# A change to a kernel

A Trainium2 kernel in raw Bass. Each change is traced through the code before it is run; then its result is given, and at the end why.

## The inputs

From the reference program:

~~~python
D_MODEL = 1024
BATCH = 1
SEQ = 256
DEPTH = 2
GRID_W = 64
CTX_LEN = 256
N_EVEN = (DEPTH + 1) // 2
N_ODD = DEPTH // 2
EPS = 1e-6
ROPE_HEAD_DIM = 64
ROPE_FREQS = ROPE_HEAD_DIM // 4
ROPE_BASE = 10000.0
SC_WIDTH = D_MODEL // 2
DA_HEADS = 4
DA_HEAD_DIM = ROPE_HEAD_DIM
DA_V_DIM = 2 * DA_HEAD_DIM
DA_QK_WIDTH = DA_HEADS * 2 * DA_HEAD_DIM
DA_WIDTH = DA_HEADS * DA_V_DIM
Q_BLOCK = 128
EVEN_SPLITS = (SC_WIDTH, 2 * SC_WIDTH, 3 * SC_WIDTH, 3 * SC_WIDTH + DA_QK_WIDTH, 3 * SC_WIDTH + 2 * DA_QK_WIDTH)
EVEN_IN = 3 * SC_WIDTH + 2 * DA_QK_WIDTH + DA_WIDTH
EVEN_OUT = SC_WIDTH + DA_WIDTH
POOL_WINDOWS = (2, 4, 8, 16)
POOL_RADII = tuple(w // 2 for w in POOL_WINDOWS)
POOL_GROUPS = 4
POOL_WIDTH = D_MODEL // 2
POOL_GROUP_DIM = POOL_WIDTH // POOL_GROUPS
RET_HEADS = 4
RET_QK_DIM = ROPE_HEAD_DIM
RET_V_DIM = 2 * RET_QK_DIM
RET_QK_WIDTH = RET_HEADS * RET_QK_DIM
RET_WIDTH = RET_HEADS * RET_V_DIM
RET_CHUNK = 128
ODD_OUT = POOL_WIDTH + RET_WIDTH
TOP_K = 4
def setup_inputs(seed=0):
    out = dict(first_inputs(seed))
    for name, value in second_inputs(seed + 1).items():
        if name != "x":
            out[name + "_2"] = value
    return out
def setup_inputs(seed=0):
    import zlib
    import numpy as np
    out = dict(_drawn_inputs(seed))
    spreads = {}
    factors = {'da_q_norm': 5.52,
     'da_k_norm': 4.811,
     'da_lq1': 7.666,
     'da_lk1': 8.0,
     'da_lq2': 6.449,
     'da_lk2': 8.0,
     'da_subln_g': 2.728,
     'pool_scale': 3.641,
     'ret_gn_g': 6.269,
     'ffn_conv_b': 8.0,
     'g_post_mix_2': 2.937,
     'attn_norm_w_2': 2.945,
     'hgrn_lb_2': 3.703,
     'hgrn_norm_w_2': 6.402,
     'g_post_ffn_2': 4.393,
     'b_router_2': 4.231,
     'b_gu_2': 8.0,
     'b_down_2': 8.0}
    for name, (base, spread) in spreads.items():
        noise = np.random.default_rng([zlib.crc32(name.encode()), seed]).standard_normal(out[name].shape)
        drawn = base * np.exp(spread * noise) if base else spread * noise
        out[name] = __import__('jax').numpy.asarray(drawn.astype(out[name].dtype))
    for name, factor in factors.items():
        out[name] = (out[name] * factor).astype(out[name].dtype)
    return out
~~~

## The kernel

This version passes the check below. Parts that the changes do not touch are left out, as marked.

~~~python
from contextlib import ExitStack
import numpy as np
import concourse.bass as bass
from concourse import mybir
ALU = mybir.AluOpType
ACT = mybir.ActivationFunctionType
AX = mybir.AxisListType
F32 = mybir.dt.float32
I32 = mybir.dt.int32
P = 128
D = 1024
DC = D // P
S = 256
T2 = 512
FFN = 2816
FC = FFN // P
EPS = 1e-6
LAM0 = 0.2
NE = 32
# ... lines 20 to 25 stand in the diff
HC = 32
VEC = [("cin", 16), ("c2", 8), ("mod_b0", 48), ("n1_0", 8), ("n2_0", 8), ("scw", 12), ("qg", 1), ("kg", 1),
       ("lq1", 1), ("lk1", 1), ("lq2", 1), ("lk2", 1), ("subln", 1), ("hlb", 8),
       ("mod_b1", 48), ("mod_b2", 48), ("n1_1", 8), ("n2_1", 8),
       ("pscale", 4), ("decf", 4), ("decb", 4), ("gng", 1),
       ("fcw_0", 66), ("fcw_1", 66), ("fcb_0", 22), ("fcb_1", 22),
       ("gpm", 8), ("gqm", 8), ("anw", 4), ("hnw", 4), ("gpf", 8), ("gqf", 8),
       ("bgu", 512), ("bdn", 256)]
TAB = [("ones", 256), ("eps", 1), ("ident", 128), ("bd64", 128), ("rot", 128), ("cos", 256), ("sin", 256),
       ("tri", 128), ("hmask", 128), ("rbase", 256), ("iota", 2 * CAP), ("bidx", MAXB + 1),
       ("hreset", 256), ("fold4", NE), ("fold", 64)]
LATE = [("lncnt", 512), ("invc", 1024)]
def offsets(spec):
    at, out = 0, {}
    for name, n in spec:
        out[name] = (at, n)
        at += n
    return out, at
VOFF, NV = offsets(VEC)
TOFF, NT = offsets(TAB)
VLATE, TLATE = VOFF["mod_b1"][0], TOFF["tri"][0]
def tables():
    t = {}
    p = np.arange(P)
    t["ident"] = np.eye(P)
    t["ones"] = np.ones((P, 2 * P))
# ... lines 52 to 74 left out
    t["iota"] = np.broadcast_to(np.arange(2 * CAP) % CAP, (P, 2 * CAP))
    t["bidx"] = np.broadcast_to(np.arange(MAXB + 1), (P, MAXB + 1))
# ... lines 77 to 80 left out
    return [np.ascontiguousarray(np.concatenate([np.asarray(t[n], np.float32).reshape(P, w) for n, w in spec], axis=1))
            for spec in (TAB, LATE)]
def program(nc, xin, vec, tab, late, brouter, mod_w, ev_w_in, ev_w_out, od_w_in, od_w_out, pool_w,
            ffn_w_up, ffn_w_down, w_ada, w_in2, w_out2, w_router, w_gu, w_down, out):
    with ExitStack() as ctx:
        def sb(name, shape, dt=F32):
# ... lines 87 to 96 stand in the diff
        modv = sb("modv", [P, 3, 48, 2])
        gsc = sb("gsc", [P, 6, DC, 2])
        cs = sb("cs", [P, DC, 32])
        sel = sb("sel", [P, 64])
        sm = sb("sm", [P, 128])
        brow = sb("brow", [1, NE])
        rows = sb("rows", [P, 2, 256])
        topi = sb("topi", [P, 8], mybir.dt.uint32)
        wr = sb("wr", [P, DC, NE])
        itab = rows.rearrange("p a b -> p (a b)")[:, 0:3 * (MAXB + 1)].bitcast(I32).rearrange("p (r b) -> p r b", r=3)
        bank = [ctx.enter_context(nc.psum_tensor(f"bank{i}", [P, 512], F32)) for i in range(8)]
        def V(name, a=0, b=None):
            at, n = VOFF[name]
            return vecs[:, at + a:at + (n if b is None else b)]
        def V1(name, i=0):
            return V(name, i, i + 1)
        def C(name, a=0, b=None):
            at, n = TOFF[name]
            return tabs[:, at + a:at + (n if b is None else b)]
        ident, ones, bd64, rotm = C("ident"), C("ones", 0, P), C("bd64"), C("rot")
        def late_row(i):
            return xT[:, i, S:T2]
# ... lines 119 to 131 left out
        w_full = [sem(f"w_full{i}") for i in range(RING)]
        w_used = sem("w_used")
        names = {}
        def G(name):
            if name not in names:
                names[name] = sem(name)
            return names[name]
# ... lines 139 to 142 left out
        places = []
        ring_now = [RING]
        ring_use = [[0, -1] for _ in range(RING)]
        def place():
            i = min(range(ring_now[0]), key=lambda i: ring_use[i][1])
            uses, last = ring_use[i]
            ring_use[i] = [uses + 1, len(places)]
            places.append((i, uses, last))
            return i, uses
        def full(eng, key):
            b, n = turn[key]
            eng.wait_ge(bank_full[b], n + 1)
            return bank[b]
# ... lines 156 to 158 left out
        def release(ins, key):
            ins.then_inc(bank_free[turn[key][0]], 1)
# ... lines 161 to 195 left out
        AM = [half(41), half(47)]
        ST = [[big[:, 21 + n // 4, P * (n % 4):P * (n % 4) + P] for n in range(8)],
# ... lines 198 to 200 left out
            q0 = 64 * (hs[0] % 2)
            return tiles[q0:q0 + 64, hs[0] // 2:hs[0] // 2 + len(hs), P * qt:P * qt + P]
        def a2_turned(c):
            return (0, 1, 2, 3) if c < 2 else (0, 1, 4, 5)
        def a2_stat(u):
# ... lines 206 to 215 stand in the diff
        GL = big[:, 6, :]
        LI = big[:, 7, :]
        SI = big[:, 8, :]
        AV = big[:, 9, :]
        AC = big[:, 10, :]
# ... lines 221 to 228 stand in the diff
        posn = big[:, 13, 0:64].rearrange("p (t e) -> p t e", t=2)
        gate = big[:, 13, 64:128].rearrange("p (t e) -> p t e", t=2)
        offt = big[:, 13, 128:128 + MAXB + 1]
        lg = big[:, 13, 192:256].rearrange("p (t e) -> p t e", t=2)
        lr = big[:, 13, 256:320].rearrange("p (t e) -> p t e", t=2)
        msk = big[:, 13, 320:384].rearrange("p (t e) -> p t e", t=2)
        cum = big[:, 13, 384:416]
# ... lines 236 to 244 stand in the diff
                for i in range(4)]
        WSUM = [wring[:, NARROW + 2 + i, :].rearrange("p (t k n) -> p t k n", t=4, k=4) for i in range(2)]
        PART = [[wring[:, NARROW + 4, 768 * i + S * x:768 * i + S * x + S] for x in range(3)] for i in range(2)]
        COUT = [tmp[:, 4:6, :], big[:, 22:24, :]]
        PRODUCTS = {}
        order = 0
        for i in range(NPAIR + 1):
            for name in (("first", "t4", "t2", "t1", "b21", "t3") if i == 0 else
                         ("first", "b22", "t2", "t1", "b21", "t3", "t4")):
# ... lines 254 to 257 left out
        def pair_banks(i, half):
            return [bank[4 * (i % 2) + x][:, 0:half] for x in range(4)]
        PAIR_SLOT = {}
        SUMMED = [(0, 5)] + [(1, part) for part in range(5)] + [(2, 1), (2, 2)]
        at_half = [wring[:, NARROW + i // 2, D * (i % 2):D * (i % 2) + D] for i in range(10)]
        MODW = at_half[0:3]
        LATEW, LATE_SUM = [wring[:, 9, 0:D], wring[:, 9, D:], wring[:, 10, 0:D]], [wring[:, 11, 0:D], wring[:, 11, D:]]
        ACC = [at_half[6:8], at_half[3:5], at_half[5:7], at_half[7:8], at_half[8:9], at_half[9:10],
# ... lines 266 to 272 left out
        MOE = {}
# ... lines 274 to 277 left out
        def _(pe):
            pending = [0]
            def mm(o, l, r, start, stop, inc=None):
                ins = pe.matmul(o, l, r, start=start, stop=stop, skip_group_check=True)
                if inc is not None:
                    ins.then_inc(inc, 1)
                elif pending[0]:
                    ins.then_inc(w_used, 1)
                    pending[0] -= 1
                return ins
            def claim(key, b=None):
                if b is None:
# ... lines 290 to 295 left out
                return bank[b], bank_full[b]
            def slot(src):
                stream.append(src)
                i, uses = place()
                pe.wait_ge(w_full[i], 16 * (uses + 1))
                return wring[:, i, :]
            def done():
                pending[0] += 1
            def stat(key, mat, srcs, waits):
                bk, fl = claim(key)
                for i, s in enumerate(srcs):
                    waits(i)
                    last = i == len(srcs) - 1
                    mm(bk[:, 0:s.shape[-1]], mat, s, i == 0, last, fl if last else None)
            def norm(n):
                T = NORM[n][2]
                stat(("stat", n), ones, [hT[:, c, 0:T] for c in range(DC)],
# ... lines 313 to 324 left out
            def modulation(m, part):
                w = (mod_w[0], mod_w[1], w_ada[0])[m].rearrange("(p t) n -> p t n", t=8)
                bk, fl = claim(("mr", m, part), 7)
                for s in range(4):
                    ws = slot((w[:, 2 * s:2 * s + 2, D * part:D * part + D], 2048)).rearrange("p (k n) -> p k n", k=2)
# ... lines 330 to 335 left out
            def reduce(m, part):
                i = SUMMED.index((m, part))
                ws = ACC[i]
# ... lines 339 to 354 left out
            def project(keys, src, n, T, wait=True, first=0, tok0=0):
                ws = slot(src).rearrange("p (k n) -> p k n", k=8)
# ... lines 357 to 364 left out
            def project_rows(tag, w, c0, n, tiles, cols=range(2)):
                for s in cols:
                    ws = slot(colsrc(w, c0 + 256 * s)).rearrange("p (k n) -> p k n", k=8)
# ... lines 368 to 374 left out
            def contract(tag, w, srcs, T, waits, behind=None, between=None):
                ng = (len(srcs) + 7) // 8
                for pair in range(4):
                    b2 = [claim((tag, 2 * pair + cc)) for cc in range(2)]
                    for g in range(ng):
                        k0, k1 = 8 * g, min(8 * g + 8, len(srcs))
                        ws = slot(colsrc(w, 256 * pair, 256, k0, k1)).rearrange("p (k n) -> p k n", n=256)
# ... lines 382 to 393 left out
            def ffn_seven(l, T):
                n, half = 1 + 2 * l, T // 2
                norm(n)
                own = {}
# ... lines 398 to 538 left out
            def fill(u, held):
                ws = held.rearrange("p (k n) -> p k n", k=8)
# ... lines 541 to 566 left out
            for h in range(4):
                stat(("os", h), ones, [hT[:, h, :]], lambda i: pe.wait_ge(G("o_squared"), h + 1))
# ... lines 569 to 617 left out
            ws = slot((pool_w[0].rearrange("g c d -> c g d"), 512))
# ... lines 619 to 658 left out
            def a_pv(pair):
# ... lines 660 to 663 left out
                for i in range(len(hs)):
                    for kt in range(qt + 1):
                        for u, (bk, fl) in zip(pair, bks):
                            h = A2[u][1][i]
                            q0 = 64 * (h % 2)
                            at = P * (i * (qt + 1) + kt)
# ... lines 670 to 678 left out
            def hgrn_in(h):
# ... lines 680 to 684 left out
                for g in range(4):
                    bk, fl = claim(("dl", h, g))
                    ns = [n for n in (g, g + 4) if n < 7]
                    for n in ns:
                        mm(bk[:, P * (n // 4):P * (n // 4) + P],
# ... lines 690 to 692 left out
            def hgrn_out(h):
# ... lines 694 to 696 left out
                for tt in range(2):
                    mm(bk[:, P * tt:P * tt + P], IR[tt][:, P * h:P * h + P], AM[h % 2][:, P * tt:P * tt + P],
                       tt == 0, False)
                for n in range(1, 8):
                    mm(bk[:, HC * n:HC * n + HC], ST[h % 2][n], QE[h][:, HC * n:HC * n + HC],
# ... lines 702 to 731 left out
            for h in range(4):
                stat(("or2", h), ones, [hT[:, 4 + h, 0:S]], lambda i: freed(pe, ("or", h)))
            contract("wo2", w_out2[0], CAT2, S, lambda k: pe.wait_ge(G("cat2"), k + 1))
            stat("post", ones, [hT[:, c, 0:S] for c in range(DC)], lambda c: freed(pe, ("wo2", c)))
# ... lines 736 to 738 left out
            for i in range(4):
                for q in range(4):
                    ins = mm(bk[NE * q:NE * q + NE, P * i:P * i + P], V("bgu")[:, 4 * q + i::16], ident, i == 0, i == 3)
            ins.then_inc(fl, 1)
            bk, fl = claim("bd")
            for i in range(2):
                for r in range(4):
                    ins = mm(bk[NE * r:NE * r + NE, P * i:P * i + P], V("bdn")[:, 2 * r + i::8], ident, i == 0, i == 1)
# ... lines 747 to 750 left out
            for k in range(DC):
                s = k % 4
                hwait(5, k)
                mm(bk[NE * s:NE * s + NE, 0:S], wr[:, k, :], hT[:, k, 0:S], k < 4, k >= 4, fl if k == DC - 1 else None)
            freed(pe, "lp")
            for tt in range(2):
                bk, fl = claim(("lg", tt))
                mm(bk[:, 0:NE], LP[:, P * tt:P * tt + P], C("fold4"), True, False)
                mm(bk[:, 0:NE], ones[0:1, :], brow[0:1, :], False, True, fl)
            def turn_h2(tt):
                for g in range(2):
                    bk, fl = claim(("h2", tt, g), 6 + g)
                    for i in range(4):
                        ins = pe.transpose(bk[:, P * i:P * i + P], hT[:, 4 * g + i, P * tt:P * tt + P], ident)
# ... lines 765 to 768 left out
            for tt in range(2):
                bk, fl = claim(("rank", tt))
                mm(bk[:, 0:NE], C("tri"), msk[:, tt, :], True, tt == 0, fl if tt == 0 else None)
                if tt:
                    mm(bk[:, 0:NE], ones, msk[:, 0, :], False, True, fl)
            bk, fl = claim("count")
            for tt in range(2):
                mm(bk[:, 0:NE], ones, msk[:, tt, :], tt == 0, tt == 1, fl if tt else None)
# ... lines 777 to 783 stand in the diff
                for r in range(4):
                    ins = mm(bk[NE * r:NE * r + NE, P * tt:P * tt + P], gate[:, tt, :], ident, tt == 0, tt == 1)
            ins.then_inc(fl, 1)
            base = len(stream)
# ... lines 788 to 796 stand in the diff
                if inc is not None:
                    ins.then_inc(inc, 1)
            def halves(bk, i):
                return bk[CAP * i:CAP * i + CAP, :]
            def kchunk(x, k):
                at = P * (k % 4) + CAP * (k // 4)
                return x[:, at:at + CAP]
            def gather(sels, inc):
                pe.wait_ge(G("m_sel"), sels)
# ... lines 806 to 812 stand in the diff
                    ins = pe.transpose(dst[:, P * c:P * c + P], src[:, P * c:P * c + P], ident)
                ins.then_inc(inc, 1)
            def turn_act(hf):
                for c in (2 * hf, 2 * hf + 1):
                    at = 256 * (c // 2) + c % 2
                    ins = pe.transpose(bank[6 + c // 2][:, P * c:P * c + P], AV[:, at:at + 255:2], ident)
                    if c % 2:
                        ins.then_inc(G("m_at"), 1)
            def token_ids(sels, inc):
                pe.wait_ge(G("m_sel"), sels)
                for tt in range(2):
                    xmm(bank[7][0:1, 0:CAP], IDS[:, tt:tt + 1], SEL[:, tt, :], tt == 0, tt == 1,
                        G("m_rows") if tt else inc)
            def bias():
# ... lines 827 to 835 stand in the diff
                            inc = G("m_glu") if q == 1 else G("m_lin")
                        elif t < 7 and q == 3:
                            inc = G("moe_used")
                        elif t == 0 and q == 0:
                            inc = first
                        xmm(halves(bank[4 + q // 2], q % 2), kchunk(XG, t), ws[:, T2 * q:T2 * q + T2], False, t == 7, inc)
            def down(e, n, ss=range(4)):
                for s in ss:
                    if s < 2:
                        pe.wait_ge(G("m_ac"), 2 * n + s - 1)
                    ws = wslot(GUC + s, e).rearrange("p (j n) -> p j n", j=2)
                    for j in range(2):
                        k = 2 * s + j
                        for i in range(2):
                            last = j == 1 and i == 1
                            xmm(halves(bank[6], i), kchunk(AC, k), ws[:, j, T2 * i:T2 * i + T2], k == 0, k == 7,
                                (G("m_y") if s == 3 else G("moe_used")) if last else None)
            def scatter(inc=None, halfway=None):
                for c4 in range(4):
                    if c4 == 2 and halfway:
                        halfway()
                    for i in range(2):
                        c = 4 * i + c4
                        xmm(bank[c // 2][:, S * (c % 2):S * (c % 2) + S],
                            YK[CAP * i:CAP * i + CAP, P * c4:P * c4 + P], SGT[CAP * i:CAP * i + CAP, :],
# ... lines 861 to 866 left out
            nblk = pe.value_load(itab[0:1, 2, MAXB:MAXB + 1], min_val=NE, max_val=MAXB - 1)
            pe.wait_ge(G("m_rows_out"), 1)
            flip(bank[7], XS, 4, G("m_x"))
# ... lines 870 to 872 left out
            gate_up(range(8), 0)
            gather(2, G("moe_used"))
# ... lines 875 to 877 left out
            for i in range(2):
                for r in range(4):
                    of = slice(NE * r, NE * r + NE)
                    xmm(accs[r][:, S * i:S * i + S], BD[of, P * i:P * i + P], GT[of, :], i == 0, True)
# ... lines 882 to 884 left out
            flip(bank[7], XS, 4, G("m_x"))
# ... lines 886 to 888 left out
            pe.wait_ge(G("m_oh"), 2)
            bias()
            down(0, 1, range(2))
            token_ids(3, None)
            down(0, 1, range(2, 4))
# ... lines 894 to 903 stand in the diff
                    pe.wait_ge(G("m_oh"), b + 2)
                    pe.wait_ge(G("m_lin_in"), b + 1)
                pe.wait_ge(G("m_yk"), b)
                scatter(None, banks_read)
                bias()
# ... lines 909 to 915 left out
            flip(bank[7], SGS.rearrange("p t s -> p (t s)"), 2, G("m_gt"))
# ... lines 917 to 920 left out
            for n, c in enumerate((0, 1, 2, 3, 6, 7, 4, 5)):
# ... lines 922 to 925 left out
                mm(bank[4][:, 0:S], ones, hT[:, c, 0:S], n == 0, n == DC - 1, G("fin_stat") if n == DC - 1 else None)
        @block.scalar
        def _(act):
            chain = [0]
            def link(ins):
                chain[0] += 1
                ins.then_inc(G("act_chain"), 1)
                act.wait_ge(G("act_chain"), chain[0])
            def A(o, i, f, **kw):
                return act.activation(o, i, f, **kw)
            def rstd(key, o, n, width):
                bk = full(act, key)
                r = A(o, bk[:, 0:width], ACT.Ln, scale=1.0 / n, bias=C("eps"))
# ... lines 939 to 943 left out
            def norm_root(n, ready):
# ... lines 945 to 947 left out
                for c in range(DC):
                    ready(c)
                    A(hT[:, c, 0:T], xT[:, c, 0:T], ACT.Square).then_inc(G("x_squared"), 1)
# ... lines 951 to 967 left out
            def ffn_seven(l, T):
                half = T // 2
                for i in range(NPAIR + 1):
                    if i < NPAIR:
                        act.wait_ge(G(f"st_prod{l}"), PRODUCTS[i, "first"])
                        if i >= 2:
                            act.wait_ge(G(f"st_c22{l}"), i - 1)
                        A(PART[i % 2][0][:, 0:half], pair_banks(i, half)[0], ACT.Copy).then_inc(G(f"st_p1{l}"), 1)
# ... lines 976 to 985 left out
                    if i < NPAIR:
# ... lines 987 to 992 left out
                        A(COUT[i % 2][:, 0, 0:half], pair_banks(i, half)[0], ACT.Copy).then_inc(G(f"st_c11{l}"), 1)
# ... lines 994 to 1090 left out
            act.dma_start(xT[:, 2:DC, S:T2], late.rearrange("p (k s) -> p k s", s=S)).then_inc(G("late_loaded"), 16)
            link(A(sm[:, 24:32], vecs[:, VOFF["decf"][0]:VOFF["decf"][0] + 8], ACT.Exp))
            link(A(sm[:, 24:32], sm[:, 24:32], ACT.Copy, scale=-1.0))
            def decay(h):
# ... lines 1095 to 1099 left out
                A(EXPB, DISTB, ACT.Exp, scale=sm[:, 28 + h:29 + h]).then_inc(G("decays"), 1)
# ... lines 1101 to 1133 left out
            A(sm[:, 32:36], sm[:, 32:36], ACT.Sigmoid).then_inc(G("lb"), 1)
# ... lines 1135 to 1164 left out
            def a_exp(u):
                qt, hs = A2[u]
                w = P * (qt + 1)
                st = a2_stat(u)
                act.wait_ge(G("a_max"), u + 1)
                for i in range(len(hs)):
                    ins = A(tmp[:, u % 4, w * i:w * i + w], tmp[:, u % 4, w * i:w * i + w], ACT.Exp,
                            bias=st[:, i:i + 1], accum_out=st[:, 4 + i:5 + i])
                ins.then_inc(G("a_exp"), 1)
            def a_copy(u):
# ... lines 1175 to 1177 left out
                release(A(tmp[:, 4 + u % 2, :], bk[:, :], ACT.Copy), ("apt", u))
            def a_take(u):
# ... lines 1180 to 1183 left out
                A(a2_heads(OA_ALL, u), o, ACT.Copy)
                release(A(a2_heads(hT[:, :, S:T2], u), o, ACT.Square), ("ao", u))
            def copy_kdt(h):
# ... lines 1187 to 1189 left out
                release(A(KDT[h % 2], bk[:, 0:S], ACT.Copy), ("kdt", h))
            def take_or(h):
                bk = full(act, ("or", h))
                A(OR[h], bk[:, 0:S], ACT.Copy)
# ... lines 1194 to 1229 left out
            for c in range(DC):
                bk = full(act, ("wo2", c))
                A(Y2[c], bk[:, 0:S], ACT.Copy, scale=pgain[:, c:c + 1])
# ... lines 1233 to 1236 left out
            release(A(BG, bk[:, :], ACT.Copy), "bg")
            bk = full(act, "bd")
            release(A(BD, bk[:, 0:S], ACT.Copy), "bd")
            norm(5, lambda c: act.wait_ge(G("x_mixed"), c + 1))
            bk = full(act, "lp")
            release(A(LP, bk[:, 0:S], ACT.Copy), "lp")
# ... lines 1243 to 1249 stand in the diff
                A(rt[:, 32 * tt:32 * tt + 32], lg[:, tt, :], ACT.Exp, bias=sm[:, 104 + tt:105 + tt]).then_inc(G("gate_exp"), 1)
            take_h2(1)
            bk = full(act, "gt")
            release(A(GT, bk[:, 0:S], ACT.Copy), "gt")
            def take_rows_x(n):
                act.wait_ge(G("m_rows"), n)
                A(XS, bank[7][:, :], ACT.Copy).then_inc(G("m_rows_out"), 1)
            def take_columns(n):
                act.wait_ge(G("m_xn"), n - 2)
                act.wait_ge(G("m_lin"), n - 1)
                A(XG, XN, ACT.Copy).then_inc(G("m_xg"), 1)
            def sig(n):
                act.wait_ge(G("m_glu_in"), n)
                A(SI, GL, ACT.Sigmoid, scale=1.702).then_inc(G("m_sig"), 1)
            def take_act(n):
# ... lines 1265 to 1270 stand in the diff
            act.wait_ge(G("tables"), 2)
            nblk = act.value_load(itab[0:1, 2, MAXB:MAXB + 1], min_val=NE, max_val=MAXB - 1)
# ... lines 1273 to 1284 stand in the diff
            for c in range(6):
                A(hT[:, c, 0:S], bank[c // 2][:, S * (c % 2):S * (c % 2) + S], ACT.Square).then_inc(G("fin_sq_act"), 1)
            act.wait_ge(G("fin_stat"), 1)
            link(A(tmp[:, 0, 0:S], bank[4][:, 0:S], ACT.Ln, scale=1.0 / D, bias=C("eps")))
            A(tmp[:, 0, 0:S], tmp[:, 0, 0:S], ACT.Exp, scale=-0.5).then_inc(G("fin_rstd"), 1)
        @block.vector
        def _(dve):
            chain = [0]
            v = dve
            def link(ins):
                chain[0] += 1
                ins.then_inc(G("dve_chain"), 1)
                dve.wait_ge(G("dve_chain"), chain[0])
            def TT(o, a, b, op):
                return v.tensor_tensor(o, a, b, op)
            def TS(o, a, s1, s2, op0, op1=None):
                return v.tensor_scalar(o, a, s1, s2, op0, op1) if op1 is not None else v.tensor_scalar(o, a, s1, None, op0)
# ... lines 1302 to 1319 left out
            def norm(n):
                T = NORM[n][2]
                dve.wait_ge(G("rstd"), n + 1)
                for c in range(DC):
                    TT(hT[:, c, 0:T], xT[:, c, 0:T], tmp[:, 0, 0:T], MUL).then_inc(G("x_scaled"), 1)
            def residual(tag, m, part, T):
                for c in range(DC):
                    bk = full(dve, (tag, c))
                    for hf in range(T // S):
                        ins = STT(xT[:, c, S * hf:S * hf + S], bk[:, S * hf:S * hf + S],
                                  modv[:, m, 8 * part + c, hf:hf + 1], xT[:, c, S * hf:S * hf + S], MUL, ADD)
# ... lines 1331 to 1333 left out
            def accumulate(m, part, ts=range(8)):
                i = SUMMED.index((m, part))
                for t in ts:
# ... lines 1337 to 1346 left out
            def residual_pair(tag, m, part, pair, T):
                for c in (2 * pair, 2 * pair + 1):
                    bk = full(dve, (tag, c))
                    for hf in range(T // S):
                        ins = STT(xT[:, c, S * hf:S * hf + S], bk[:, S * hf:S * hf + S],
                                  modv[:, m, 8 * part + c, hf:hf + 1], xT[:, c, S * hf:S * hf + S], MUL, ADD)
                    release(ins, (tag, c))
            def weight_sums(l, i):
                at, uses, last = places[PAIR_SLOT[l, i]]
                ws = wring[:, at, :].rearrange("p (k n) -> p k n", k=8)
                b11, b12, b21, b22 = ws[:, 0:4, 0:P], ws[:, 0:4, P:], ws[:, 4:8, 0:P], ws[:, 4:8, P:]
                t1, t2, t3, t4 = (WSUM[i % 2][:, t] for t in range(4))
                dve.wait_ge(w_full[at], 16 * (uses + 1))
# ... lines 1360 to 1457 left out
            TT(sm[0:64, 1:2], V("lq2")[0:64], V("lk2")[0:64], MUL).then_inc(G("lam_prod"), 1)
            TT(sm[:, 32:36], V("hlb", 0, 4), V("hlb", 4, 8), SUB).then_inc(G("lb_diff"), 1)
# ... lines 1460 to 1464 left out
            TS(sm[:, 4:5], sm[:, 2:3], sm[:, 3:4], LAM0, SUB, ADD).then_inc(G("lam"), 1)
# ... lines 1466 to 1483 left out
            def att_max(u):
# ... lines 1485 to 1491 left out
                TS(sm[:, o:o + 2], sm[:, o + 6:o + 8], -0.125, None, MUL).then_inc(G("att_max"), 1)
            def att_p(u):
# ... lines 1494 to 1496 left out
                e0, e1 = tmp[:, 2 * (u % 2), 0:w], tmp[:, 2 * (u % 2) + 1, 0:w]
# ... lines 1498 to 1501 left out
                STT(e0, e0, sm[:, o + 4:o + 5], e1, MUL, SUB).then_inc(G("att_p"), 1)
# ... lines 1503 to 1574 left out
                link(v.tensor_tensor_scan(cs_, C("ones"), RCAT[g], 0.0, MUL, ADD))
# ... lines 1576 to 1593 left out
            TS(sm[:, 36:40], sm[:, 32:36], -1.0, 1.0, MUL, ADD).then_inc(G("lb_rest"), 1)
            norm(4)
            dve.wait_ge(G("lb_rest"), 1)
            for h in range(4):
                freed(dve, ("frg", h))
                TS(KD[h], KE[h], sm[:, 36 + h:37 + h], sm[:, 32 + h:33 + h], MUL, ADD).then_inc(G("forget"), 1)
# ... lines 1600 to 1610 left out
            def gates(h):
# ... lines 1612 to 1616 left out
                TS(sm[:, 120:121], sm[:, 32:33], 1.0, None, MUL).then_inc(G("g_ready"), 1)
            def a_max(u):
                qt, hs = A2[u]
                n, w = len(hs), P * (qt + 1)
                st = a2_stat(u)
# ... lines 1622 to 1629 left out
                TS(st[:, 0:n], st[:, 4:4 + n], -1.0, None, MUL).then_inc(G("a_max"), 1)
            def a_p(u):
                qt, hs = A2[u]
                n, w = len(hs), P * (qt + 1)
                st = a2_stat(u)
# ... lines 1635 to 1637 left out
                TT(t, t, st[:, 0:n].unsqueeze(2).to_broadcast([P, n, w]), MUL).then_inc(G("a_p"), 1)
            def hgrn_states(h):
# ... lines 1640 to 1642 left out
                am, st = AM[h % 2], ST[h % 2]
# ... lines 1644 to 1646 left out
                for n in range(7):
                    bk = full(dve, ("dl", h, n % 4))
                    d = bk[:, P * (n // 4):P * (n // 4) + P]
                    if n == 0:
                        ins = v.tensor_copy(st[1], d)
                    else:
                        ins = STT(st[n + 1], st[n], DECAY(h)[:, n:n + 1], d, MUL, ADD)
# ... lines 1654 to 1658 left out
                TS(sm[:, 121:122], sm[:, 32:33], 1.0, None, MUL).then_inc(G("states"), 1)
# ... lines 1660 to 1691 left out
            for c in range(DC):
                link(TT(Y2[c], Y2[c], tmp[:, 0, 0:S], MUL))
                TT(xT[:, c, 0:S], xT[:, c, 0:S], Y2[c], ADD).then_inc(G("x_mixed"), 1)
            norm(5)
            top = sm[:, 40:56]
            idxf = sm[:, 56:64]
            for tt in range(2):
# ... lines 1699 to 1703 left out
                link(TS(sm[:, 104 + tt:105 + tt], top[:, 8 * tt:8 * tt + 1], -1.0, None, MUL))
                link(v.tensor_copy(idxf, topi[:, 0:8]))
                link(TS(msk[:, tt, :], C("iota", 0, NE), idxf[:, 0:1], None, ALU.is_equal))
                for i in range(1, 4):
                    ins = STT(msk[:, tt, :], C("iota", 0, NE), idxf[:, i:i + 1], msk[:, tt, :], ALU.is_equal, ADD)
# ... lines 1709 to 1712 left out
                TS(sm[:, 122:123], sm[:, 32:33], 1.0, None, MUL).then_inc(G("neg_top"), 1)
# ... lines 1714 to 1721 left out
            link(TS(nb, bk[:, 0:NE], float(CAP), 1.0, ALU.is_gt, ADD))
            for i in range(2, 4):
                ins = STT(nb, bk[:, 0:NE], float(CAP * i), nb, ALU.is_gt, ADD)
# ... lines 1725 to 1727 left out
            freed(dve, "count")
            link(v.tensor_tensor_scan(cum, C("ones", 0, NE), nb, 0.0, MUL, ADD))
            minus_p = C("rbase", 0, 1)
            link(TS(le, cum, minus_p, 0.0, ADD, ALU.is_le))
            link(TT(le2, le, cum, MUL))
            v.tensor_reduce(col[:, 0:1], le, AX.X, ADD)
# ... lines 1734 to 1741 stand in the diff
            TS(itab[:, 1, 0:NE], cum, -1.0, None, ADD)
            link(v.tensor_copy(itab[:, 2, MAXB:MAXB + 1], cum[:, NE - 1:NE]))
            TS(sm[:, 123:124], sm[:, 32:33], 1.0, None, MUL).then_inc(G("tables"), 1)
            for tt in range(2):
                dve.wait_ge(G("gate_exp"), tt + 1)
                link(v.tensor_tensor_reduce(out=gate[:, tt, :], in0=rt[:, 32 * tt:32 * tt + 32], in1=msk[:, tt, :],
                                            scale=1.0, scalar=0.0, op0=MUL, op1=ADD,
                                            accum_out=sm[:, 106 + tt:107 + tt]))
                link(v.reciprocal(sm[:, 108 + tt:109 + tt], sm[:, 106 + tt:107 + tt]))
                link(TS(gate[:, tt, :], gate[:, tt, :], sm[:, 108 + tt:109 + tt], None, MUL))
# ... lines 1752 to 1757 stand in the diff
            def select(e, b):
                for tt in range(2):
                    ins = TS(SEL[:, tt, :], C("iota", 0, CAP), offt[:, bass.ds(b, 1)], posn[:, tt, bass.ds(e, 1)], ADD,
                             ALU.is_equal)
                ins.then_inc(G("m_sel"), 1)
            def one_hot(e):
                one = C("fold").rearrange("p (l e) -> p l e", l=2)[:, :, bass.ds(e, 1)]
                v.tensor_copy(OH, one.to_broadcast([P, 2, CAP])).then_inc(G("m_oh"), 1)
            def gselect(e, b, n):
                for tt in range(2):
                    ins = TS(SGS[:, tt, :], C("iota"), offt[:, bass.ds(b, 1)], posn[:, tt, bass.ds(e, 1)], ADD,
                             ALU.is_equal)
                ins.then_inc(G("m_gs_raw"), 1)
                dve.wait_ge(G("m_gs_raw"), n)
                for tt in range(2):
                    ins = TS(SGS[:, tt, :], SGS[:, tt, :], gate[:, tt, bass.ds(e, 1)], None, MUL)
                ins.then_inc(G("m_gs"), 1)
            def take_x(n):
                dve.wait_ge(G("m_x"), n)
                v.tensor_copy(XG, bank[7][:, :]).then_inc(G("m_xg"), 1)
            def activate(n, e):
                dve.wait_ge(G("m_glu"), n)
                TS(GL, bank[4][:, :], 7.0, None, ALU.min).then_inc(G("m_glu_in"), 1)
                one_hot(e)
                dve.wait_ge(G("m_lin"), n)
                TS(LI, bank[5][:, :], 7.0, -7.0, ALU.min, ALU.max).then_inc(G("m_lin_in"), 1)
# ... lines 1784 to 1788 left out
                TT(AV, LI, SI, MUL).then_inc(G("m_act"), 1)
            def take_ids(n, held):
                dve.wait_ge(G("m_rows"), n + 1)
                if held is not None:
                    dve.wait_ge(G("m_xn"), held)
                v.tensor_copy(ITOK[0:1, :], bank[7][0:1, 0:CAP]).then_inc(G("m_tok"), 1)
            def take_y(n):
                dve.wait_ge(G("m_y"), n)
                v.tensor_copy(YK, bank[6][:, :]).then_inc(G("m_yk"), 1)
            dve.wait_ge(G("tables"), 2)
            nblk = dve.value_load(itab[0:1, 2, MAXB:MAXB + 1], min_val=NE, max_val=MAXB - 1)
            one_hot(0)
            select(0, 0)
            e1 = dve.value_load(itab[0:1, 0, 1:2], min_val=0, max_val=NE - 1)
            dve.wait_ge(G("m_rows"), 1)
            select(e1, 1)
            take_x(1)
            activate(1, e1)
            e2 = dve.value_load(itab[0:1, 0, 2:3], min_val=0, max_val=NE - 1)
# ... lines 1808 to 1811 left out
            with dve.Fori(1, nblk) as b:
                ep = dve.value_load(itab[0:1, 0, bass.ds(b - 1, 1)], min_val=0, max_val=NE - 1)
                en = dve.value_load(itab[0:1, 0, bass.ds(b + 1, 1)], min_val=0, max_val=NE - 1)
                es = dve.value_load(itab[0:1, 0, bass.ds(b + 2, 1)], min_val=0, max_val=NE - 1)
# ... lines 1816 to 1819 left out
                activate(b + 1, en)
                take_ids(b + 2, b)
            fgain = sm[:, 112:120]
            TT(fgain, V("gqf"), modv[:, 2, 40:48, 0], MUL)
            el = dve.value_load(itab[0:1, 0, bass.ds(nblk - 1, 1)], min_val=0, max_val=NE - 1)
# ... lines 1825 to 1832 stand in the diff
                ins = STT(YF[c], bank[c // 2][:, S * (c % 2):S * (c % 2) + S], fgain[:, c:c + 1], tmp[:, 0, 0:S], MUL, MUL)
                if c < DC - 1:
                    ins.then_inc(G("y_final"), 1)
                else:
                    link(ins)
                    TT(xT[:, c, 0:S], xT[:, c, 0:S], YF[c], ADD).then_inc(G("x_last"), 1)
        @block.gpsimd
        def _(pool):
            source = hT.rearrange("p (i c) t -> p i c t", i=2)
            target = XN.rearrange("p (c i s) -> p i c s", c=4, i=2)
            pool.wait_ge(G("tables"), 2)
            nblk = pool.value_load(itab[0:1, 2, MAXB:MAXB + 1], min_val=NE, max_val=MAXB - 1)
            with pool.Fori(1, nblk) as b:
                pool.wait_ge(G("m_tok"), b)
                pool.wait_ge(G("m_xg"), b + 1)
                pool.tensor_tensor(PACE, IDS[0:1, 0:1], IDS[0:1, 1:2], ALU.add)
                for g in range(CAP // 16):
                    _, toks = nc.values_load_multi_w_load_instructions(
                        ITOK[0:1, 16 * g:16 * g + 16], engines=[pool.engine], min_val=0, max_val=S - 1,
                        skip_runtime_bounds_check_because="each is 0 or the number of one token, below S")
                    for i, t in enumerate(toks):
                        s = 16 * g + i
                        ins = pool.tensor_copy(target[:, :, :, s:s + 1], source[:, :, :, bass.ds(t, 1)])
                ins.then_inc(G("m_xn"), 1)
            for c in range(DC - 1):
                pool.wait_ge(G("y_final"), c + 1)
                pool.tensor_tensor(xT[:, c, 0:S], xT[:, c, 0:S], YF[c], ALU.add).then_inc(G("x_final"), 1)
        @block.sync
        def _(sp):
            sp.dma_start(xT[:, :, :], xin).then_inc(G("x_loaded"), 16)
            n0 = MOE["slot0"]
            def load(n, src, w):
                i = places[n][0]
                sp.dma_start(wring[:, i, 0:w] if len(src.shape) == 2 else
                             wring[:, i, 0:w].rearrange("p (k n) -> p k n", k=src.shape[1]),
                             src).then_inc(w_full[i], 16)
            def wait_free(n):
                i, uses, last = places[n]
                if last >= 0:
                    sp.wait_ge(w_used, min(last + 1, n))
                if last == PAIR_SLOT["back", 0]:
                    for part in range(5):
                        full(sp, ("mr", 1, part))
                if last == PAIR_SLOT["back", 1]:
                    full(sp, ("mr", 2, 1))
                    full(sp, ("mr", 2, 2))
            def load_mod(n):
                m, part = SUMMED[n // 8]
                t = n % 8
                if n == 0:
                    sp.wait_ge(w_used, PAIR_SLOT["free"])
                if n == 8:
                    sp.wait_ge(G("st_prod0"), PRODUCTS[NPAIR - 1, "b22"])
                    sp.wait_ge(G("st_out0"), NPAIR)
                if n == 48:
                    sp.wait_ge(G("st_prod1"), PRODUCTS[NPAIR - 1, "b22"])
                    sp.wait_ge(G("st_out1"), NPAIR)
                if n >= 3:
                    sp.wait_ge(G("mod_acc"), summed[n - 2])
                w = (mod_w[0], mod_w[1], w_ada[0])[m].rearrange("(p t) n -> p t n", t=8)
                sp.dma_start(mod_tile(n), w[:, t, D * part:D * part + D]).then_inc(G(f"modw_in{n % 3}"), 16)
            at = PAIR_SLOT["down", 0] + NARROW - 1
            beside = {PAIR_SLOT["out"] + NARROW - 1: range(0, 8), at: range(8, 16), at + 1: range(16, 28),
                      at + 2: range(28, 38), at + 3: range(38, 48), PAIR_SLOT["down", 1] + NARROW - 1: range(48, 56),
                      PAIR_SLOT["down", 1] + NARROW: range(56, 64)}
            for n, (src, w) in enumerate(stream):
                wait_free(n)
                load(n, src, w)
                for k in beside.get(n, ()):
                    load_mod(k)
            def expert(s, e):
# ... lines 1904 to 1921 stand in the diff
            sp.wait_ge(G("stored"), 16 * DC)
def columns(a):
    return np.asarray(a).reshape(-1, P).T
def kernel(**inputs):
    import concourse.bacc as _bacc
# ... lines 1927 to 1964 left out
~~~

## The check

Each version is built for the chip and then run in the instruction-level simulator with its race detector on. The run must end, and the outputs must be finite and agree with the reference within bounds. A version can fail by a data race, a semaphore race, a deadlock, NaN or inf, wrong values, a read of memory that it has not written, or a refusal by the build. The simulator fills memory that was never written with NaN and refuses most reads of bytes that still belong to an earlier tile.

## Change 1, to the kernel above

~~~diff
--- before.py
+++ after.py
@@ -20,6 +20,7 @@
 CAP = 64
 MAXB = S * 4 // CAP + NE
 RING = 12
+AHEAD = 3
 NARROW = 7
 SLOT = 2048
 GUC = 8
@@ -87,10 +88,11 @@
             return ctx.enter_context(nc.sbuf_tensor(name, shape, dt))
         def sem(name):
             return ctx.enter_context(nc.semaphore(name))
-        wring = sb("wring", [P, RING, SLOT])
+        mem = sb("mem", [P, 24 * T2 + RING * SLOT])
+        big = mem[:, 0:24 * T2].rearrange("p (a b) -> p a b", b=T2)
+        wring = mem[:, 24 * T2:].rearrange("p (a b) -> p a b", b=SLOT)
         xT = sb("xT", [P, DC, T2])
         hT = sb("hT", [P, DC, T2])
-        big = sb("big", [P, 24, T2])
         tmp = sb("tmp", [P, 6, T2])
         vecs = sb("vecs", [P, NV])
         tabs = sb("tabs", [P, NT])
@@ -206,10 +208,11 @@
             return sm[:, 8 * (u % 4):8 * (u % 4) + 8]
         def DECAY(h):
             return sm[:, 64 + 8 * h:72 + 8 * h]
-        H2 = big[:, 0:4, :].rearrange("p a b -> p (a b)").rearrange("p (t d) -> p t d", t=2)
+        STAGE_AT = [T2 * 16, T2 * 20, 0]
+        STAGE = [mem[:, at:at + SLOT] for at in STAGE_AT]
         XS = big[:, 4, :]
         XG = big[:, 5, :]
-        XN = big[:, 20, :]
+        XN = XS
         IDS = big[:, 14, 2 * NE + 4:2 * NE + 6]
         PACE = big[0:1, 14, 2 * NE + 6:2 * NE + 7]
         ITOK = rows.rearrange("p a b -> p (a b)")[:, 512 - CAP:512].bitcast(I32)
@@ -221,8 +224,8 @@
         YK = big[:, 11, :]
         SGT = big[:, 12, 0:S]
         SEL = big[:, 12, S:S + 2 * CAP].rearrange("p (t s) -> p t s", t=2)
-        SGS = big[:, 23, 0:4 * CAP].rearrange("p (t s) -> p t s", t=2)
-        OH = big[:, 23, 4 * CAP:6 * CAP].rearrange("p (l s) -> p l s", l=2)
+        SGS = big[:, 15, 0:4 * CAP].rearrange("p (t s) -> p t s", t=2)
+        OH = big[:, 15, 4 * CAP:6 * CAP].rearrange("p (l s) -> p l s", l=2)
         BG = tmp[:, 1, :]
         BD = tmp[:, 2, 0:S]
         GT = tmp[:, 4, 0:S]
@@ -236,9 +239,12 @@
         rt = big[:, 13, 416:512]
         le = big[:, 14, 0:NE]
         le2 = big[:, 14, NE:2 * NE]
-        col = big[:, 14, 2 * NE:2 * NE + 3]
-        diag = big[:, 15, 0:2 * (MAXB + 1)]
+        col = big[:, 14, 2 * NE:2 * NE + 4]
+        ends = big[:, 14, 2 * NE + 8:3 * NE + 8]
+        diag = big[:, 14, 128:128 + 3 * (MAXB + 1)]
         LP = GL[:, 0:S]
+        def h2(tt, g):
+            return xT[:, 4 * tt + 2 * g:4 * tt + 2 * g + 2, S:T2]
         pgain = sm[:, 112:120]
         NPAIR = FC
         HSUM = [wring[:, NARROW + i // 2, 1024 * (i % 2):1024 * (i % 2) + 1024].rearrange("p (k s) -> p k s", k=4)
@@ -777,7 +783,7 @@
             turn_h2(1)
             pe.wait_ge(G("diag"), 1)
             bk, fl = claim("tab")
-            mm(bk[:, 0:2 * (MAXB + 1)], ones, diag, True, True, fl)
+            mm(bk[:, 0:3 * (MAXB + 1)], ones, diag, True, True, fl)
             pe.wait_ge(G("gates"), 1)
             bk, fl = claim("gt")
             for tt in range(2):
@@ -788,9 +794,14 @@
             MOE["slot0"] = base
             for s in range(RING):
                 place()
-            def wslot(s, e):
+            def wslot(s, e, b=None):
                 i, uses, last = places[base + s]
-                pe.wait_ge(w_full[i], e * 16 + 16 * (uses + 1))
+                if s >= AHEAD:
+                    pe.wait_ge(w_full[i], e * 16 + 16 * (uses + 1))
+                elif b is None:
+                    pe.wait_ge(w_full[i], 16 * (uses + 1))
+                else:
+                    pe.wait_ge(G("m_staged"), b * AHEAD + (s + 1 - AHEAD))
                 return wring[:, i, :]
             def xmm(o, l, r, start, stop, inc=None):
                 ins = pe.matmul(o, l, r, start=start, stop=stop, skip_group_check=True)
@@ -806,7 +817,7 @@
                 for tt in range(2):
                     for i in range(2):
                         last = tt == 1 and i == 1
-                        xmm(halves(bank[7], i), SEL[:, tt, :], H2[:, tt, T2 * i:T2 * i + T2], tt == 0, tt == 1,
+                        xmm(halves(bank[7], i).rearrange("p (a b) -> p a b", b=S), SEL[:, tt, :], h2(tt, i), tt == 0, tt == 1,
                             G("m_rows") if last else inc if (tt == 0 and i == 0) else None)
             def flip(dst, src, n, inc):
                 for c in range(n):
@@ -827,9 +838,9 @@
                 for hf, i in ((0, 0), (1, 1), (0, 1), (1, 0)):
                     rows_of = slice(64 * hf, 64 * hf + 64)
                     xmm(halves(bank[4 + hf], i), OH[rows_of, i, :], BG[rows_of, :], True, False)
-            def gate_up(ts, e, first=None):
+            def gate_up(ts, e, first=None, b=None):
                 for t in ts:
-                    ws = wslot(t, e)
+                    ws = wslot(t, e, b)
                     for q in range(4):
                         inc = None
                         if t == 7 and q % 2:
@@ -894,10 +905,10 @@
             with pe.Fori(1, nblk) as b:
                 e = pe.value_load(itab[0:1, 0, bass.ds(b, 1)], min_val=0, max_val=NE - 1)
                 pe.wait_ge(G("m_xg"), b + 1)
-                gate_up(range(2), e, G("moe_used"))
+                gate_up(range(2), e, G("moe_used"), b)
                 pe.wait_ge(G("m_gs"), b)
                 flip(bank[7], SGS.rearrange("p t s -> p (t s)"), 2, G("m_gt"))
-                gate_up(range(2, 8), e)
+                gate_up(range(2, 8), e, None, b)
                 pe.wait_ge(G("m_sgt"), b)
                 token_ids(b + 3, G("moe_used"))
                 def banks_read():
@@ -1243,7 +1254,7 @@
             def take_h2(tt):
                 for g in range(2):
                     bk = full(act, ("h2", tt, g))
-                    release(A(H2[:, tt, T2 * g:T2 * g + T2], bk[:, :], ACT.Copy), ("h2", tt, g))
+                    release(A(h2(tt, g), bk[:, :].rearrange("p (a b) -> p a b", b=S), ACT.Copy), ("h2", tt, g))
             take_h2(0)
             for tt in range(2):
                 act.wait_ge(G("neg_top"), tt + 1)
@@ -1265,6 +1276,16 @@
                 for hf in range(2):
                     act.wait_ge(G("m_at"), 2 * n + hf - 1)
                     A(AC[:, S * hf:S * hf + S], bank[6 + hf][:, S * hf:S * hf + S], ACT.Copy).then_inc(G("m_ac"), 1)
+            def stage(b, nxt, keep):
+                for s in range(AHEAD):
+                    act.wait_ge(G(f"m_stage{s}"), nxt * 16 + 16)
+                act.wait_ge(G("moe_used"), b * RING + AHEAD)
+                A(big[0:1, 14, 304:305], IDS[0:1, 0:1], ACT.Copy)
+                for s in range(AHEAD):
+                    i = places[MOE["slot0"] + s][0]
+                    own = 24 * T2 + SLOT * i
+                    A(wring[:, i, :], mem[:, bass.ds(keep * (own - STAGE_AT[s]) + STAGE_AT[s], SLOT)],
+                      ACT.Copy).then_inc(G("m_staged"), 1)
             def take_g(n):
                 act.wait_ge(G("m_gt"), n)
                 A(SGT, bank[7][:, 0:S], ACT.Copy).then_inc(G("m_sgt"), 1)
@@ -1273,12 +1294,18 @@
             take_rows_x(1)
             sig(1)
             take_rows_x(2)
+            e1 = act.value_load(itab[0:1, 0, 1:2], min_val=0, max_val=NE - 1)
+            keep0 = act.value_load(itab[0:1, 2, 0:1], min_val=0, max_val=1)
             take_act(1)
+            stage(0, e1, keep0)
             with act.Fori(1, nblk) as b:
+                nxt = act.value_load(itab[0:1, 0, bass.ds(b + 1, 1)], min_val=0, max_val=NE - 1)
+                keep = act.value_load(itab[0:1, 2, bass.ds(b, 1)], min_val=0, max_val=1)
                 take_g(b)
                 sig(b + 1)
                 take_columns(b + 2)
                 take_act(b + 1)
+                stage(b, nxt, keep)
             take_g(nblk)
             logs()
             act.wait_ge(G("moe_done"), 1)
@@ -1734,8 +1761,15 @@
             link(v.tensor_reduce(col[:, 1:2], le2, AX.X, ALU.max))
             TS(col[:, 0:1], col[:, 0:1], float(NE - 1), None, ALU.min)
             link(TS(col[:, 2:3], col[:, 1:2], minus_p, -float(CAP), ADD, MUL))
+            for st in range(AHEAD):
+                TS(big[:, 14, 300 + st:301 + st], sm[:, 32:33], 1.0, None, MUL).then_inc(G(f"m_stage{st}"), 16)
+            TS(ends, cum, minus_p, 1.0, ADD, ALU.is_equal).then_inc(G("ends"), 1)
+            dve.wait_ge(G("ends"), 1)
+            link(v.tensor_reduce(col[:, 3:4], ends, AX.X, ADD))
+            link(TS(col[:, 3:4], col[:, 3:4], -1.0, 1.0, MUL, ADD))
+            TS(diag[:, 2 * (MAXB + 1):], C("ident", 0, MAXB + 1), col[:, 3:4], None, MUL)
             TS(diag[:, 0:MAXB + 1], C("ident", 0, MAXB + 1), col[:, 0:1], None, MUL)
-            link(TS(diag[:, MAXB + 1:], C("ident", 0, MAXB + 1), col[:, 2:3], None, MUL))
+            link(TS(diag[:, MAXB + 1:2 * (MAXB + 1)], C("ident", 0, MAXB + 1), col[:, 2:3], None, MUL))
             TS(sm[:, 126:127], sm[:, 32:33], 1.0, None, MUL).then_inc(G("diag"), 1)
             for tt in range(2):
                 TS(IDS[:, tt:tt + 1], minus_p, -1.0, float(P * tt), MUL, ADD)
@@ -1752,6 +1786,7 @@
             TS(sm[:, 125:126], sm[:, 32:33], 1.0, None, MUL).then_inc(G("gates"), 1)
             bk = full(dve, "tab")
             v.tensor_copy(itab[:, 0, :], bk[:, 0:MAXB + 1])
+            v.tensor_copy(itab[:, 2, 0:MAXB], bk[:, 2 * (MAXB + 1):2 * (MAXB + 1) + MAXB])
             release(v.tensor_copy(offt, bk[:, MAXB + 1:2 * (MAXB + 1)]), "tab")
             freed(dve, "tab")
             TS(sm[:, 124:125], sm[:, 32:33], 1.0, None, MUL).then_inc(G("tables"), 1)
@@ -1825,8 +1860,8 @@
             gselect(el, nblk - 1, nblk)
             take_y(nblk)
             dve.wait_ge(G("moe_done"), 1)
-            link(v.tensor_copy(big[:, 19, :], bank[3][:, :]))
-            y = big[:, 19, :].rearrange("p (c s) -> p c s", s=S)
+            link(v.tensor_copy(SI, bank[3][:, :]))
+            y = SI.rearrange("p (c s) -> p c s", s=S)
             TT(hT[:, 6:8, 0:S], y, y, MUL).then_inc(G("fin_sq_dve"), 1)
             dve.wait_ge(G("fin_rstd"), 1)
             for c in range(DC):
@@ -1904,18 +1939,29 @@
                 if s < GUC:
                     return w_gu[0, e, P * s:P * s + P, :]
                 return w_down[0, e, 256 * (s - GUC):256 * (s - GUC) + 256, :].rearrange("(p j) n -> p j n", p=P)
+            def expert_at(s, e):
+                return (w_gu[0, bass.ds(e, 1), P * s:P * s + P, :].rearrange("a p n -> p (a n)") if s < GUC else
+                        w_down[0, bass.ds(e, 1), 256 * (s - GUC):256 * (s - GUC) + 256, :].rearrange(
+                            "a (p j) n -> p j (a n)", p=P))
             for s in range(RING):
                 wait_free(n0 + s)
                 load(n0 + s, expert(s, 0), SLOT)
+            sp.wait_ge(G("x_mixed"), DC)
+            for s in range(AHEAD):
+                sp.dma_start(STAGE[s], expert(s, 1)).then_inc(G(f"m_stage{s}"), 16)
             sp.wait_ge(G("tables"), 1)
-            with sp.Fori(1, NE) as e:
+            with sp.Fori(1, NE - 1) as e:
                 c = sp.value_load(itab[0:1, 1, bass.ds(e - 1, 1)], min_val=0, max_val=MAXB - 2)
-                for s in range(RING):
+                for s in range(AHEAD, RING):
                     sp.wait_ge(G("moe_used"), c * RING + (s + 1))
-                    src = (w_gu[0, bass.ds(e, 1), P * s:P * s + P, :].rearrange("a p n -> p (a n)") if s < GUC else
-                           w_down[0, bass.ds(e, 1), 256 * (s - GUC):256 * (s - GUC) + 256, :].rearrange(
-                               "a (p j) n -> p j (a n)", p=P))
-                    load(n0 + s, src, SLOT)
+                    load(n0 + s, expert_at(s, e), SLOT)
+                for s in range(AHEAD):
+                    sp.wait_ge(G("m_staged"), c * AHEAD + (s + 1))
+                    sp.dma_start(STAGE[s], expert_at(s, e + 1)).then_inc(G(f"m_stage{s}"), 16)
+            c = sp.value_load(itab[0:1, 1, NE - 2:NE - 1], min_val=0, max_val=MAXB - 2)
+            for s in range(AHEAD, RING):
+                sp.wait_ge(G("moe_used"), c * RING + (s + 1))
+                load(n0 + s, expert(s, NE - 1), SLOT)
             for c in range(DC):
                 sp.wait_ge(G("x_final") if c < DC - 1 else G("x_last"), c + 1 if c < DC - 1 else 1)
                 sp.dma_start(out[P * c:P * c + P, :], xT[:, c, 0:S]).then_inc(G("stored"), 16)
~~~

### Trace

**Step 1. Hunks in order.**
- `AHEAD = 3` is new.
- `mem` replaces `big` and `wring`; `big` is its columns 0 to 12287, `wring` the rest.
- H2 is removed. `STAGE` becomes three 2048-column pieces: big rows 16-19, 20-23 and 0-3. XN becomes XS (row 4).
- SGS and OH move from row 23 to row 15.
- `col` grows to 4, `ends` is new, `diag` moves to row 14 with three parts, and `h2` lies in `xT[:, :, S:T2]`.
- The "tab" matmul is 147 wide.
- `wslot` waits on `m_staged` for slots 0-2 inside the loop.
- `gather` reads `h2`; `gate_up` takes `b`.
- ScalarE gains `stage`; `take_h2` writes `h2`.
- VectorE writes `ends`, the keep row, and increments `m_stage0..2` by 16.
- The final `y` uses SI.
- SP loads expert e+1 into STAGE and slots 3-11 of expert e into the ring.

**Step 2. Space and views.** The old tensors take 24*512 + 12*2048 = 36864 words per partition; `mem` is exactly that, so space does not grow. The largest own address is 12288 + 2048*11, whose piece ends at 36864, in bounds. Each view keeps partition as dim 0 with a one-row step, as the Trainium skill requires for operands.

**Step 3. Row 14 overlap.** le 0-31, le2 32-63, col 64-67, IDS 68-69, PACE 70, ends 72-103, diag 128-274, VectorE scratch 300-302, ScalarE scratch 304. All are disjoint. MAXB is 48, so three parts make 147, below the bank's 512 columns. itab rows have 49 words; the keep copy fills row 2 columns 0-47, leaving nblk at column 48. ITOK starts at column 448 of `rows`, past 147.

**Step 4. Is keep right?** `TS(ends, cum, minus_p, 1.0, ADD, ALU.is_equal)` gives cum - p == 1, true where block p is the last of an expert, provided `rbase` column 0 is -p, as the name and `IDS` arithmetic say. cum rises by at least 1 per expert, so the sum is 0 or 1, and keep = 1 - sum. The `ends` wait and the links on both column-3 writes order the chain; the third diag part precedes the `G("diag")` increment on the same queue, and the linked diag write follows it. ScalarE reads keep only after `tables` 2, which follows the tab release.

**Step 5. Staging by hand.** Take expert 0 with one block, so cum[0]=1, keep[0]=0, e1=1. SP loads expert 1 to STAGE; each `m_stage` goes to 16 + 16 = 32. `stage(0, 1, 0)` waits for 32, then `moe_used` >= 3 (t = 0, 1, 2 of block 0), and copies STAGE to the ring, giving `m_staged` 1, 2, 3. PE block 1 waits 1*3 + (s+1-3) = 1, 2, 3. This agrees.

Middle trip, b=7 of an expert with two blocks: keep=1, source address = own, so the slot is copied onto itself, and block 8 finds the same weights. nxt is the same expert, already reached.

Last trip, b = nblk-1: column 0 of nblk is capped to 31, so the wait is 31*16+16 = 512. Supplies are 16 + 31*16 = 512. Met.

**Step 6. moe_used count.** Block 0: t0-t6 give 7, `gather(2, ...)` 8, down s=0-2 gives 11, and the next block's `first` gives 12. In block b, t2 makes 12b+3, exactly `b * RING + AHEAD`. Thus ScalarE overwrites slots 0-2 only after their last readers.

**Step 7. Cycle?** SP for expert e waits, for s=11, on `c*12+12`, which is `first` in block c+1. That matmul needs `m_staged` c*3+1, from stage(c), which needs expert e in STAGE. Expert e was staged in the previous SP trip (or before the loop for e=1). No cycle. SP then waits `m_staged` c*3+1..3 and overwrites STAGE[s] after the copy that read it. The tail loads slots 3-11 of expert 31 with c of NE-2; its STAGE load came in trip 30. Slots 3-11 get one load per expert, so `w_full` arithmetic stands.

ScalarE order: stage(b) follows take_act(b+1), so block b's `down` is not held back by it.

**Step 8. Two sources on m_stage.** VectorE adds 16 and the DMA adds 16, unordered with each other. Can a wait pass early? A wait for 32 needs both in full, since further DMAs need `m_staged` from this same stage. A wait for 16 arises only when nxt=0; VectorE's 16 is already ordered before it through `tables` 2, and keep is 1, so STAGE is not read. The DMA's partial steps, which the Trainium skill's DMA page warns of, cannot matter: the full total is required wherever STAGE is read. What remains is whether the detector objects to unordered increments by themselves when expert 0 spans two blocks. By effect the wait is sound. The same skill gives 1 as the increment for compute semaphores, without stating that 16 is refused; this leaves some risk open.

**Step 9. STAGE against older data.** The first STAGE DMAs wait `x_mixed` >= DC. That follows all Y2 adds, which follow wo2, CAT2 and the mixers. Old residents after that point were H2, XN, SGS/OH and y; all four have moved. YF's definition is left out, but it is written after `moe_done`, once the stage traffic is over.

**Step 10. XN on XS.** Pool's first write at b=1 waits `m_xg` >= 2, the second take_x, which follows the second flip's `m_x`. The flip reads XS before that. The second `take_rows_x` precedes it. Closed.

**Step 11. h2 in xT.** Eight pieces [P,2,256] cover rows 0-7 exactly as 4*tt+2*g. The late tables there are read by mixers before `x_mixed`, as far as printed; the unseen readers lie in left-out lines. Later norms use columns 0:S, and the store reads 0:S. Matmul free shapes [2,256] match on both sides, still one bank.

**Step 12. Row 15, SI.** diag has left row 15, and no printed line places anything else there. At the end SI's readers on VectorE are earlier in queue, and `moe_done` follows the activations. The ScalarE dummy reads IDS, written before `tables`.

**Step 13. Weighing.** The riskiest access is ScalarE's dynamic read of STAGE and write of slots 0-2. `act.wait_ge(G("moe_used"), b * RING + AHEAD)`, the `m_stage` wait and SP's `m_staged` wait close it. The shared `m_stage` increments are the chief remaining doubt, a possible semaphore race. The forecast is a pass.

Verdict before the run: it passes the check (chance of passing: 69 in 100).

### Result

The version passed the check. It also gave the right result on a Trainium2 chip.

## Why change 1 passed

A near version failed with a data race:

~~~text
RaceCondition: Single-core race (core 0)
WRITE(sm) without proper synchronization with prior op WRITE(sm) which is DVE instruction #1182, but this WRITE is only synchronized with DVE instructions through #1181.
Prior Instruction I-8726 : DVE TensorScalarPtr out=[dt.float32@sm_set+121:[[128, 128], [1, 1]]] in=[dt.float32@sm_set+32:[[128, 128], [1, 1]], 1] op0=AluOpType.mult reverse0=False op1=AluOpType.bypass reverse1=False apply_transpose=False is_tensor_scalar_addr=False is_scalar_tensor_tensor=False is_tensor_tensor_scan=False negate_second_output=False  update:S[m_stage0]+=16
[cut]
~~~

From that version to this one:

~~~diff
--- before.py
+++ after.py
@@ -1281,5 +1281,5 @@
                     act.wait_ge(G(f"m_stage{s}"), nxt * 16 + 16)
                 act.wait_ge(G("moe_used"), b * RING + AHEAD)
-                A(PACE, IDS[0:1, 0:1], ACT.Copy)
+                A(big[0:1, 14, 304:305], IDS[0:1, 0:1], ACT.Copy)
                 for s in range(AHEAD):
                     i = places[MOE["slot0"] + s][0]
@@ -1763,5 +1763,5 @@
             link(TS(col[:, 2:3], col[:, 1:2], minus_p, -float(CAP), ADD, MUL))
             for st in range(AHEAD):
-                TS(sm[:, 121:122], sm[:, 32:33], 1.0, None, MUL).then_inc(G(f"m_stage{st}"), 16)
+                TS(big[:, 14, 300 + st:301 + st], sm[:, 32:33], 1.0, None, MUL).then_inc(G(f"m_stage{st}"), 16)
             TS(ends, cum, minus_p, 1.0, ADD, ALU.is_equal).then_inc(G("ends"), 1)
             dve.wait_ge(G("ends"), 1)
~~~

The easiest place to break is the new VectorE loop over `st`, three consecutive instructions whose results nobody reads. `TS(big[:, 14, 300 + st:301 + st], sm[:, 32:33], 1.0, None, MUL)` gives each its own column, 300, 301 and 302, so no two write the same bytes and no wait between them is needed.

The near version wrote `sm[:, 121:122]` in all three. Its message names the prior write at `sm_set+121` with `S[m_stage0]+=16`, DVE #1182, and says the second write is synchronized only through #1181. The second write is cut; it is likely the next trip, for `m_stage1`. The deciding rule is the race detector's, as the message shows it: two VectorE writes of the same bytes need a wait or an explicit drain between them; queue order alone does not count.

The other differing line moves ScalarE's dummy from `PACE` to column 304. Pool also writes `PACE`, after waiting only for `tables`, `m_tok` and `m_xg`; for the dummy in `stage(0, e1, keep0)` no printed wait orders the pair. That likely second race was not run.

The staging itself holds: ScalarE waits for `m_stage` and `moe_used`, and SP waits for `m_staged` before refilling STAGE.

The trace in hindsight. Step 3 lists the scratch columns 300-302 and 304 as disjoint, which is the fact that decides the case, but no step asks why three unread VectorE writes need separate columns or whether ScalarE's dummy meets Pool's.

Step 11 is false in "Eight pieces [P,2,256] cover rows 0-7": `h2` with tt and g each 0 or 1 gives four pieces of two rows.

The counts 147, 12b+3 and 512 recount correctly. Steps 6, 9, 10, 11 and 12 rest partly on left-out lines (the loop's `down` in step 6, the second `take_x` in step 10), and step 4 on the unseen `rbase`. The pass settles step 8's doubt for this run: the build and detector accept a VectorE increment of 16 on a semaphore that DMAs also raise. Whether expert 0 spans two blocks is not shown.

To carry over. When a change adds dummy writes only to carry semaphore increments, check that each writes bytes no other unordered write touches, including the previous trip of the same loop on the same engine.
